# A change to a kernel

A Trainium2 kernel in raw Bass. Each change is traced through the code before it is run; then its result is given, and at the end why.

## The inputs

From the reference program:

~~~python
D_MODEL = 1024
BATCH = 1
SEQ = 1024
DEPTH = 1
DEC_BATCH = 8
DEC_SEQ = 4
PAST_LEN = 2048
PAGE_SIZE = 128
N_HEADS = 8
HEAD_DIM = 64
ATT_WIDTH = N_HEADS * HEAD_DIM
CONV_GROUPS = 8
CONV_GROUP_CH = 64
CONV_CH = CONV_GROUPS * CONV_GROUP_CH
CONV_WIDTH = 3
D_FF = 4 * D_MODEL
Q_BLOCK = 128
EPS = 1e-6
N_MOD = 6
SB_SCALE = 1.0 / math.sqrt(HEAD_DIM)
SB_BIAS_INIT = -8.0
IN_SPLITS = (ATT_WIDTH,) * 3 + (CONV_CH,) * 3 + (D_MODEL,) * 2
IN_WIDTH = sum(IN_SPLITS)
IN_OFFSETS = np.cumsum(IN_SPLITS)[:-1].tolist()
kernel_name = "stickbreak_shortconv_gated_hybrid_step"
_drawn_inputs = setup_inputs
def setup_inputs(seed: int = 0) -> dict:
    key = jax.random.key(seed)
    ks = jax.random.split(key, 24)
    n_pages = PAST_LEN // PAGE_SIZE
    n_used = DEC_BATCH * n_pages
    n_phys = n_used + max(1, n_used // 4)
    f32 = jnp.float32
    nrm = lambda k, s, scale: jax.random.normal(k, s, f32) * scale
    page_table = jax.random.permutation(ks[7], n_phys)[:n_used].reshape(DEC_BATCH, n_pages).astype(jnp.int32)
    return {
        "x_prompt": nrm(ks[0], (BATCH, SEQ, D_MODEL), 1.0),
        "x_sample": nrm(ks[1], (DEC_BATCH, DEC_SEQ, D_MODEL), 1.0),
        "c_prompt": nrm(ks[2], (BATCH, D_MODEL), 1.0),
        "c_sample": nrm(ks[3], (DEC_BATCH, D_MODEL), 1.0),
        "cache_k": nrm(ks[4], (DEPTH, n_phys, PAGE_SIZE, N_HEADS, HEAD_DIM), 1.0),
        "cache_v": nrm(ks[5], (DEPTH, n_phys, PAGE_SIZE, N_HEADS, HEAD_DIM), 1.0),
        "state_conv": nrm(ks[6], (DEPTH, DEC_BATCH, CONV_WIDTH - 1, CONV_CH), 1.0),
        "page_table": page_table,
        "rms_g1": 1.0 + nrm(ks[8], (DEPTH, D_MODEL), 0.02),
        "rms_g2": 1.0 + nrm(ks[9], (DEPTH, D_MODEL), 0.02),
        "w_ada": nrm(ks[10], (DEPTH, D_MODEL, N_MOD * D_MODEL), 0.2 * D_MODEL ** -0.5),
        "b_ada": nrm(ks[11], (DEPTH, N_MOD * D_MODEL), 0.01),
        "w_in": nrm(ks[12], (DEPTH, D_MODEL, IN_WIDTH), D_MODEL ** -0.5),
        "q_norm_g": 1.0 + nrm(ks[13], (DEPTH, HEAD_DIM), 0.02),
        "k_norm_g": 1.0 + nrm(ks[14], (DEPTH, HEAD_DIM), 0.02),
        "sb_bias": SB_BIAS_INIT + nrm(ks[22], (DEPTH, N_HEADS), 0.1),
        "conv_w": nrm(ks[15], (DEPTH, CONV_WIDTH, CONV_CH), CONV_WIDTH ** -0.5),
        "conv_b": nrm(ks[16], (DEPTH, CONV_CH), 0.01),
        "w_att_out": nrm(ks[17], (DEPTH, ATT_WIDTH, D_MODEL), ATT_WIDTH ** -0.5),
        "w_conv_out": nrm(ks[18], (DEPTH, CONV_CH, D_MODEL), CONV_CH ** -0.5),
        "w_o": nrm(ks[19], (DEPTH, D_MODEL, D_MODEL), D_MODEL ** -0.5),
        "w_mlp1": nrm(ks[20], (DEPTH, D_MODEL, D_FF), D_MODEL ** -0.5),
        "w_mlp2": nrm(ks[21], (DEPTH, D_FF, D_MODEL), D_FF ** -0.5),
    }
def setup_inputs(seed=0):
    import zlib
    import numpy as np
    out = dict(_drawn_inputs(seed))
    spreads = {}
    factors = {'cache_k': 8.0,
     'cache_v': 8.0,
     'rms_g2': 8.0,
     'b_ada': 2.856,
     'q_norm_g': 8.0,
     'k_norm_g': 2.93,
     'sb_bias': 8.0,
     'conv_b': 64.0,
     'w_att_out': 8.0,
     'state_conv': 5.905}
    for name, (base, spread) in spreads.items():
        noise = np.random.default_rng([zlib.crc32(name.encode()), seed]).standard_normal(out[name].shape)
        drawn = base * np.exp(spread * noise) if base else spread * noise
        out[name] = __import__('jax').numpy.asarray(drawn.astype(out[name].dtype))
    for name, factor in factors.items():
        out[name] = (out[name] * factor).astype(out[name].dtype)
    return out
~~~

## The kernel

This version passes the check below. Parts that the changes do not touch are left out, as marked.

~~~python
from contextlib import ExitStack
from collections import namedtuple
import numpy as np
import concourse.bass as bass
from concourse import mybir
F32 = mybir.dt.float32
F32R = mybir.dt.float32r
I32 = mybir.dt.int32
ALU = mybir.AluOpType
ACT = mybir.ActivationFunctionType
ds = bass.ds
P = 128
# ... lines 13 to 55 left out
Group = namedtuple("Group", "kind u c bank eng at before")
# ... lines 57 to 123 left out
        both = banks if kind == "s" else (banks[(n - self.base) % len(banks)],)
        before = sorted({self.held[x] for x in both if x in self.held})
# ... lines 126 to 186 left out
        before = u - 6 if u in (12, 13) else 0 if u == 4 else u - 2
# ... lines 188 to 198 left out
    return PLAN.mlp0 + max(i + 1 for i, x in enumerate(HALVES) if x.u == u)
def tiles_before(p):
    return 6 * min(p, PLAIN) + 4 * max(p - PLAIN, 0)
Tile = namedtuple("Tile", "n block half at")
TILES = {1: Tile(0, 0, 0, 1), 4: Tile(1, 1, 1, 2), 5: Tile(2, 0, 1, 1), 6: Tile(3, 1, 0, 0)}
T_AT = {GROUP_OF["m1", 0, 0, 0] + 3 + n: n for n in range(6)}
T_AT.update({GROUP_OF["m2", 0, d, 2]: n for d, n in ((1, 6), (3, 7), (5, 8), (6, 9), (7, 10))})
T_AT[GROUP_OF["s", PLAIN, 1]] = 11
T_HIGH = {GROUP_OF["m1", 1, 1, 1]: 0, GROUP_OF["m1", 1, 1, 2]: 2, GROUP_OF["m2", 0, 0, 2]: 1, GROUP_OF["m2", 0, 6, 2]: 3}
T_NTH = {0: 1, 2: 2, 1: 3, 3: 4}
Step = namedtuple("Step", "p i c n final")
STEPS = []
for _p in range(NPAIR):
    for _i in range(8):
        for _c in range((8 - _i + 3) // 4):
            _n = min(512, SEQ - P * _i - 512 * _c)
            STEPS.append(Step(_p, _i, _c, _n, P * _i + 512 * _c + _n == SEQ))
NSTEP = len(STEPS)
ITEMS = [(g, j) for g in (0, 1) for j in range(-1, PAGES)]
NITEM = len(ITEMS)
TICKS = 51
MIX0 = PLAN.phase["mix"][0]
DENSE_A, DENSE_B, ITEM_AT, TURN_AT, ADA_AT, ADA_TURN_AT = {}, {}, {}, {}, {}, {}
def ticks():
    g, m, n = MIX0, 0, 16
    end = PLAN.phase["merge"][0]
    for k in range(TICKS):
        if g < end:
            DENSE_A[k] = g
            g += 1
        if g < end and (k % 8 in (0, 1, 3, 4, 6) or k >= NSTEP):
            DENSE_B[k] = g
            g += 1
        if k % 4 != 3 and m < NITEM:
            ITEM_AT[k] = m
            m += 1
        if k in ITEM_AT and m > 1:
            TURN_AT[k] = m - 2
        elif m == NITEM and m - 1 not in TURN_AT.values():
            TURN_AT[k] = m - 1
        if k % 3 != 0 and n < 48:
            ADA_AT[k] = n
            ADA_TURN_AT[k + 1] = n
            n += 1
# ... lines 243 to 249 stand in the diff
for _k in range(TICKS):
    if _k in DENSE_A:
        PLACE_OF_GROUP[DENSE_A[_k]] = place(_k, "dense_a")
    if _k in DENSE_B:
        PLACE_OF_GROUP[DENSE_B[_k]] = place(_k, "dense_b")
def raw_order():
    out = [("dense", u) for u in range(14)]
    middle = [(PLACE_OF_GROUP[PLAN.free_at(u) - 1], "dense", u) for u in range(14, 40)]
    middle += [(place(k, "ada"), "ada", m) for k, m in ADA_AT.items()]
    late = [("dense", u) for u in range(40, len(PLAN.where))]
    return out + [(a, b) for _, a, b in sorted(middle)] + late
RAW = raw_order()
RAW_OF = {x: i for i, x in enumerate(RAW)}
NRAW = 3
ADA_FIRST = [m for b in range(DB) for m in (b, DB + b)]
ADA_ORDER = ADA_FIRST + [m for kind, m in RAW if kind == "ada"]
ADA_NTH = {m: i for i, m in enumerate(ADA_ORDER)}
def kv_order():
    out = []
    for k in range(TICKS):
        if k in ITEM_AT and ITEMS[ITEM_AT[k]][1] >= 0:
            out.append(("k", ITEM_AT[k], place(k, "sscore")))
        if k in TURN_AT and ITEMS[TURN_AT[k]][1] >= 0:
            out.append(("v", TURN_AT[k], place(k, "sav")))
    return out
KV = kv_order()
KV_OF = {x[:2]: i for i, x in enumerate(KV)}
NKV = 3
def load_order():
    first = RAW_OF["dense", 14]
    late = RAW_OF["dense", 40]
    out = []
    for i, x in enumerate(RAW):
        if first <= i < late + NRAW:
            kind, n = RAW[i - NRAW]
            if kind == "dense":
                at = PLACE_OF_GROUP[PLAN.free_at(n) - 1] if n >= 14 else -1
            else:
                at = place([k for k, m in ADA_AT.items() if m == n][0], "ada") if n >= 16 else -1
            out.append((at, 0, i))
    for i, (_, _, _) in enumerate(KV):
        out.append((KV[i - NKV][2] if i >= NKV else -1, 1, i))
    return sorted(out)
def program(nc, a):
    ctx = ExitStack()
    with ctx:
# ... lines 296 to 352 left out
        xt = inw("xt", [P, DB, T], F32, at=W)
        wvH = inw("wvH", [P, DB, ATT], F32R, at=sets_at)
        wvL = inw("wvL", [P, DB, ATT], F32R, at=ring_at + 8192)
        rst = inw("rst", [P, T], F32, at=up_at)
        hs = inw("hs", [P, DB, NS], F32, at=gt_at)
        pair = [inw(f"pair{s}", [P, 2, P], F32, at=gt_at + 1024 * (s + 1)) for s in (0, 1)]
        sqx = [put(f"sqx{b}", [P, T], F32, at=hid0 + 4 * T * (DB + b)) for b in range(DB)]
        pre_at = [act8_at + 4 * T * b for b in (7, 6, 0, 1, 2, 3, 4, 5)] + [at_at, at_at + 4096] + [ring_at + 4096 * b for b in range(6)]
        pre = [put(f"pre{n}", [P, 1024], F32, at=at) for n, at in enumerate(pre_at)]
        wxH, wxL = put("wxH", [P, 1024], F32R, at=pre_at[0]), put("wxL", [P, 1024], F32R, at=pre_at[1])
        qsq = [inw(f"qsq{s}", [P, CH], F32, at=at_at + 1408 * s) for s in (0, 1)]
        qrs = [inw(f"qrs{s}", [P, CH], F32, at=at_at + 1408 * (2 + s)) for s in (0, 1)]
        qsqH = inw("qsqH", [P, 2, CH], F32R, at=gt_at)
        qsqL = inw("qsqL", [P, 2, CH], F32R, at=gt_at + 8 * CH)
        oyH = inw("oyH", [P, DB, T], F32R, at=W)
        oyL = inw("oyL", [P, DB, T], F32R, at=W + 4 * DB * T)
        h2H = inw("h2H", [P, DB, T], F32R, at=W)
        h2L = inw("h2L", [P, DB, T], F32R, at=W + 4 * DB * T)
        top[0] = W + 8 * DB * T
        hid_at = (hid0 + 24 * T * 2, top[0])
        sc = [inw(f"sc{s}", [P, CH], F32) for s in range(3)]
        sq = [inw(f"sq{s}", [P, CH], F32) for s in (0, 1)]
        rst2 = inw("rst2", [P, T], F32)
        hs2 = inw("hs2", [P, DB, NS], F32)
        top[0] = hid_at[1] + 16 * T
        smp = [inw(f"smp{s}", [P, NS], F32) for s in (0, 1)]
        s3_at = top[0]
        s3 = inw("s3", [P, 512], F32)
        rel = [put(f"rel{s}", [P, CH], F32, at=tables_at + 4 * CH * s) for s in (0, 1)]
        rsq = [put("rsq0", [P, CH], F32, at=tables_at + 8 * CH), put("rsq1", [P, CH], F32, at=s3_at)]
        acc = (rel[0], rel[1], rsq[0])
        part = [put(f"part{n}", [P, 2, SUB], F32, at=tables_at + 8 * SUB * n if n < 2 else cT_at) for n in range(3)]
        y_samp = put("y_samp", [P, DB, NS], F32, at=ones_at)
        mixH = put("mixH", [P, DB, T], F32R, at=hid0)
        mixL = put("mixL", [P, DB, T], F32R, at=hid0 + 4 * DB * T)
        hidH = [put(f"hidH{s}", [P, 2, T], F32R, at=hid_at[s]) for s in (0, 1)]
        hidL = [put(f"hidL{s}", [P, 2, T], F32R, at=hid_at[s] + 8 * T) for s in (0, 1)]
        tH = [put(f"t{n + 1}H", [P, 4, HALF], F32R, at=hid0 + 16 * T * n) for n in range(3)]
        tL = [put(f"t{n + 1}L", [P, 4, HALF], F32R, at=hid0 + 16 * T * n + 8 * T) for n in range(3)]
        tH.append(h2H[:, 0:4, HALF:T])
        tL.append(h2L[:, 0:4, HALF:T])
        tu = [put(f"t{n + 1}u", [P, 4, HALF], F32, at=hid0 + 16 * T * n) for n in range(3)]
        tf = [put(f"t{n + 1}f", [P, 4, HALF], F32, at=hid0 + 16 * T * n + 8 * T) for n in range(3)]
        tu.append(put("t4u", [P, DB, T], F32, at=W)[:, 0:4, HALF:T])
# ... lines 397 to 403 stand in the diff
            return small[:, b + lo:e if hi is None else b + hi]
        def tb(name, rows=P, lo=0, hi=None):
            b, e = TABLES[name]
            return tables[0:rows, b + lo:e if hi is None else b + hi]
        ident = tb("ident")
        gate_dram = nc.dram_tensor("gate_scratch", (16, P, T), F32).ap()
        yc_dram = nc.dram_tensor("yc_scratch", (CB, P, T), F32).ap()
        S = {n: ctx.enter_context(nc.semaphore(n)) for n in """
            small_in tables_in x_in0 x_in1 x_in2 x_in3 x_in4 x_in5 x_in6 x_in7 consts raw_in0 raw_in1 raw_in2 split pool_step wv_done
            ada_in0 ada_in1 ada_in2 ada_in3 ada_in4 ada_in5 ada_in6 ada_in7 ada_in8 ada_in9 ada_in10 ada_in11 ada_in12
            ada_in13 ada_in14 ada_in15 squares_added csig c_ready split_high gain_ready squares_in_acc ada_copied ada_turned conv_first squares rms_done rstd dense_done bank_dve bank_act dve_step act_step
            ada_done mods_done scaled h_hi h_lo h_sample head_ready qk_sq qk_sq_hi qk_sq_lo qk_sum qk_rs qk_ready kout vout
            z_done beta_done scan_done a_done at_done at_out0 at_out1 av_done o_out
            qb_ready s_z s_beta s_scan s_a s_t s_at s_av s_osel s_g s_o
            kv_in0 kv_in1 kv_in2 spill0 spill1 conv_ready yc_ready tail_ready tail_out
            yc_in split_hi split_lo gate_in0 gate_in1 gate_in2 gate_in3 t1_done mix_add mix_hi mix_lo
            x1_done squares2 rms2_done rstd2 scaled2 h2_hi h2_lo weight_sums t_sum t_hi t_lo hid_sq hid_hi hid_lo y_ready y_out
        """.split()}
        block = ctx.enter_context(nc.Block())
        def chunk(c):
            return slice(c * CH, (c + 1) * CH)
        samp = slice(SEQ, T)
        first_cols = (slice(0, 2 * CH), slice(2 * CH, SEQ))
        QK_N = 24
        V0 = PLAN.phase["v"][0]
        MERGE0, WO0, MLP0 = (PLAN.phase[n][0] for n in ("merge", "wo", "mlp"))
        def two_banks(g):
            return psum[:, GROUPS[g].bank:GROUPS[g].bank + 2, 0:SUB]
        def hid_tile(t, p, j):
            at = HALF * TILES[j].half
            return t[p % 2][:, TILES[j].block, at:at + HALF].rearrange("p (a n) -> p a n", a=2)
        def place_of(i, n=512):
            at = slice(512 * (i % 2), 512 * (i % 2) + n)
            return wh[i // 2 % 2][:, at], wl[i // 2 % 2][:, at]
        def source_of(i, n=512):
            x = HALVES[i]
            if x.what == "S3":
                return s3[:, 0:n]
            at = 512 if x.what in (1, "A12", "S4", "A22") else 0
            return raw[RAW_OF["dense", x.u] % NRAW][:, at:at + n]
        def quarter(which, n, half):
            return (h2H, h2L)[which][:, 4 * n:4 * n + 4, HALF * half:HALF * half + HALF]
        def gate_place(x, part):
            return act8[:, 2 * ((x - 1) % 4) + part, :] if x else gt[part][:, :]
# ... lines 448 to 450 left out
        def _(sp):
            sp.dma_start(small[:, :], a["small"]).then_inc(S["small_in"], 16)
            def load_raw(i):
                kind, n = RAW[i]
                if i >= NRAW:
# ... lines 456 to 458 left out
                    else:
                        sp.wait_ge(S["ada_done"], ADA_NTH[m] + 1)
# ... lines 461 to 497 left out
            sp.wait_ge(S["z_done"], 2 * NSTEP)
# ... lines 499 to 546 left out
        def _(pool):
# ... lines 548 to 601 left out
            for k in range(TICKS):
                if k < NSTEP:
# ... lines 604 to 645 left out
        def _(pe):
# ... lines 647 to 666 left out
            def dense(g, src_h, src_l, kts=range(DB), within=None):
# ... lines 668 to 670 left out
                three(bank[GROUPS[g].bank][:, 0:CH],
                      [(*wcols(u, kt), src_h[:, kt, chunk(c)], src_l[:, kt, chunk(c)]) for kt in kts], within)\
                    .then_inc(S["dense_done"], 1)
            def ada(m, out):
                n = ADA_NTH[m]
# ... lines 676 to 678 left out
                else:
                    i = RAW_OF["ada", m]
# ... lines 681 to 687 left out
            for b in range(0, DB, 2):
                pe.wait_ge(S["squares_added"], b // 2 + 1)
                for c in range(NCH):
                    mm = pe.matmul(bank[c][:, 0:CH], ones[:, :], sqx[b][:, chunk(c)], start=b == 0, stop=b == DB - 2)
# ... lines 692 to 694 left out
            def first_units(kt, groups):
                pe.wait_ge(S["h_lo"], 2 * kt + 1)
                for g in groups:
                    u, c = GROUPS[g].u, GROUPS[g].c
                    out = bank[GROUPS[g].bank][:, 0:CH]
# ... lines 700 to 705 left out
            for kt in range(DB + 2):
# ... lines 707 to 711 left out
                if kt < DB:
                    if kt >= 2:
                        pe.wait_ge(S["mods_done"], 2 * kt - 2)
                    for x, m in enumerate((kt, DB + kt)):
                        ada(m, bank[6 + kt % 2][:, P * x:P * x + P])
                if kt >= 2:
                    first_units(kt - 2, (3, 4, 5))
                if kt < DB:
                    pe.wait_ge(S["ada_copied"], kt + 1)
                    for x in (0, 1):
                        mm = pe.matmul(bank[6 + kt % 2][:, 256 + 16 * x:256 + 16 * x + 9], pair[kt % 2][:, x, :], sm("sel9"), start=True, stop=True)
                    mm.then_inc(S["ada_turned"], 1)
            pe.wait_ge(S["h_sample"], 1)
            pe.wait_ge(S["mods_done"], 16)
            def head_sums(g):
                pe.wait_ge(S["qk_sq_lo"], g + 1)
                if g >= 2:
                    pe.wait_ge(S["qk_rs"], g - 1)
                pe.matmul(bank[6 + g % 2][:, 0:CH], head_r[:, :], qsqH[:, g % 2, :], start=True, stop=False)
                pe.matmul(bank[6 + g % 2][:, 0:CH], head_r[:, :], qsqL[:, g % 2, :], start=False, stop=True)\
                    .then_inc(S["qk_sum"], 1)
            for g in range(6, QK_N):
                dense(g, hH, hL)
                if g == 6:
                    pe.wait_ge(S["head_ready"], 1)
                if g >= 6:
                    head_sums(g - 6)
            pe.wait_ge(S["split"], 12)
            for t in range(9):
                g = V0 + t
                rows = P if t < 8 else NS
                release(g)
                three(bank[GROUPS[g].bank][0:rows, :],
                      [(hH[:, kt, t * P:t * P + rows], hL[:, kt, t * P:t * P + rows], wvH[:, kt, :], wvL[:, kt, :])
                       for kt in range(DB)]).then_inc(S["dense_done"], 1)
                if t < 6:
                    head_sums(QK_N - 6 + t)
            pe.wait_ge(S["qk_ready"], QK_N)
            pe.wait_ge(S["bank_dve"], evictions("mix", "d"))
            pe.wait_ge(S["bank_act"], evictions("mix", "a"))
            def scores(k):
                st = STEPS[k]
                for h in (0, 1):
                    half = slice(HD * h, HD * h + HD)
                    if k:
# ... lines 757 to 762 stand in the diff
                        pe.wait_ge(S["mods_done"], ADA_NTH[ADA_TURN_AT[k - 1]] + 1)
                    at = P * st.i + 512 * st.c
                    pe.matmul(bank[2 + h][:, 0:st.n], act8[half, st.p, P * st.i:P * st.i + P],
                              act8[half, NPAIR + st.p, at:at + st.n], start=True, stop=True).then_inc(S["z_done"], 1)
            def turn(k):
                st = STEPS[k]
                for h in (0, 1):
                    x = 2 * k + h
# ... lines 771 to 778 stand in the diff
            def values(k):
                st = STEPS[k]
                if st.c == 0 and k:
                    pe.wait_ge(S["o_out"], 8 * st.p + st.i)
                pe.wait_ge(S["at_out0"], k + 1)
                pe.wait_ge(S["at_out1"], k + 1)
                for j in range(st.n // P):
                    for h in (0, 1):
                        head = slice((2 * st.p + h) * HD, (2 * st.p + h + 1) * HD)
                        mm = pe.matmul(o_ps[HD * h:HD * h + HD, :], vsb[:, st.i + 4 * st.c + j, head], AT[h][:, j * P:(j + 1) * P],
                                       start=st.c == 0 and j == 0, stop=st.final and j == st.n // P - 1)
                        if j == st.n // P - 1:
                            mm.then_inc(S["av_done"], 1)
            def ada_turn(m, out):
                n = ADA_NTH[m]
                pe.wait_ge(S["ada_copied"], n - 7)
                pe.matmul(out[:, 0:9], ada_y[n % 2][:, :], sm("sel9"), start=True, stop=True).then_inc(S["ada_turned"], 1)
            def sample_scores(m, k):
                g, j = ITEMS[m]
                if m == 0:
                    pe.wait_ge(S["qb_ready"], 1)
                pe.wait_ge(S["beta_done"], min(2 * k + 1, 2 * NSTEP))
                if m:
                    pe.wait_ge(S["s_beta"], m)
                if j >= 0:
                    i = KV_OF["k", m]
                    pe.wait_ge(S[f"kv_in{i % NKV}"], 64 * (i // NKV + 1))
                n = NS if j < 0 else PAGE
                for p in range(NPAIR):
                    for s in range(GRP):
                        keys = act8[:, NPAIR + p, samp] if j < 0 else ring[i % NKV][:, s, p * P:(p + 1) * P]
                        mm = pe.matmul(sz_ps[32 * s:32 * s + 32, 0:n], qb[:, GRP * g + s, 32 * p:32 * p + 32], keys,
                                       start=p == 0, stop=p == NPAIR - 1, tile_position=(0, 32 * s))
                mm.then_inc(S["s_z"], 1)
# ... lines 813 to 822 stand in the diff
                pe.wait_ge(S["s_at"], m + 1)
                if j < 0:
                    if g:
                        pe.wait_ge(S["s_o"], g)
                    pe.matmul(O_ps[:, :], sAT[m % 2][0:NS, :], vsb[0:NS, 8, :], start=True, stop=False).then_inc(S["s_av"], 1)
                    return
                i = KV_OF["v", m]
                pe.wait_ge(S[f"kv_in{i % NKV}"], 64 * (i // NKV + 1))
                for s in range(GRP):
                    mm = pe.matmul(O_ps[32 * s:32 * s + 32, :], sAT[m % 2][:, 32 * s:32 * s + 32], ring[i % NKV][:, s, :],
                                   start=False, stop=j == PAGES - 1, tile_position=(0, 32 * s))
                mm.then_inc(S["s_av"], 1)
            def gather(g):
                pe.wait_ge(S["s_osel"], g + 1)
                if g:
                    pe.wait_ge(S["s_o"], g)
                for p in range(NPAIR):
                    mm = pe.matmul(g_ps[:, 16 * p:16 * p + 16], osel[:, p * P:(p + 1) * P], tb("selG"), start=True, stop=True)
                mm.then_inc(S["s_g"], 1)
            for k in range(TICKS):
                if k < NSTEP:
# ... lines 844 to 861 stand in the diff
                if k in TURN_AT:
                    sample_values(TURN_AT[k])
                    if ITEMS[TURN_AT[k]][1] == PAGES - 1:
                        gather(ITEMS[TURN_AT[k]][0])
                if 0 < k <= NSTEP:
                    values(k - 1)
            pe.wait_ge(S["at_out0"], NSTEP)
            pe.wait_ge(S["at_out1"], NSTEP)
            for g in range(MERGE0, WO0):
                c = GROUPS[g].c
                if g < MERGE0 + 2 * NCH:
                    pe.wait_ge(S["split_lo"], 2 * c + (1 if GROUPS[g].kind == "ya" else 2))
                dense(g, oyH, oyL, kts=range(4) if GROUPS[g].kind == "ya" else range(4, 8))
            def rms2(c, b):
                n = WO_ORDER.index((b, c))
                if b == 5:
                    pe.wait_ge(S["squares_in_acc"], ADD_NTH[n])
                else:
                    pe.wait_ge(S["squares2"], n + 1)
                pe.matmul(bank[5 + c][:, 0:CH], ones[:, :], acc[c][:, :] if b == 5 else sq[SQ_NTH[n] % 2][:, :],
                          start=b == 5, stop=b == 7).then_inc(S["rms2_done"], 1)
            sums_at = {(18, 4): (0, 5), (19, 4): (0, 6), (20, 4): (0, 7), (21, 4): (1, 5), (22, 4): (1, 6), (22, 7): (1, 7),
                       (23, 4): (2, 5), (25, 3): (2, 6), (25, 6): (2, 7)}
            def sums_within(n):
                return lambda kt: rms2(*sums_at[n, kt]) if (n, kt) in sums_at else None
            pe.wait_ge(S["s_o"], 2)
            for n in range(QK_N):
                if n < 6:
                    pe.wait_ge(S["mix_lo"], 20 + 2 * WO_ORDER[n][1])
                dense(WO0 + n, mixH, mixL, within=sums_within(n))
            def split_done(i):
                pe.wait_ge(S["split"], PLAN.mlp0 + i + 1)
            def m1(g):
                p, q, c = GROUPS[g].c
                i = PLAN.half_at["m1", p, q, 0]
                def ready(kt):
                    pe.wait_ge(S["h2_lo"], DB * c + (c == NCH - 1) + kt + 1)
                split_done(i + 1)
                release(g)
                three(bank[GROUPS[g].bank][:, 0:CH],
                      [(*wcols(i // 2 % 2, kt), h2H[:, kt, chunk(c)], h2L[:, kt, chunk(c)]) for kt in range(DB)],
                      sums_within(24 + g - MLP0) if g < MLP0 + 2 else None, ready if p == 0 and q == 0 else None)\
                    .then_inc(S["dense_done"], 1)
            def tokens(name):
# ... lines 906 to 910 left out
            def winograd(g):
# ... lines 912 to 918 left out
                for t in (0, 1):
                    cols = slice(SUB * t, SUB * t + SUB)
                    mm = three(bank[GROUPS[g].bank + t][:, 0:SUB],
                               [(w[:, kt * P:kt * P + P], wlow[:, kt * P:kt * P + P], y[:, kt, cols], yl[:, kt, cols]) for kt in range(4)])
                mm.then_inc(S["dense_done"], 1)
            def m2(g):
# ... lines 925 to 931 left out
                three(bank[GROUPS[g].bank][:, 0:CH],
# ... lines 933 to 942 left out
        def _(act):
# ... lines 944 to 957 left out
            def first_inverse(c):
                act.wait_ge(S["rms_done"], c + 1)
                mark(act.activation(rst[:, chunk(c)], bank[c][:, 0:CH], ACT.Ln, scale=1.0 / D, bias=eps[:, :]))
                own()
                act.activation(rst[:, chunk(c)], rst[:, chunk(c)], ACT.Exp, scale=-0.5).then_inc(S["rstd"], 1)
            def pair_copy(b):
# ... lines 964 to 966 left out
                act.activation(pair[b % 2][:, :, :].rearrange("p a n -> p (a n)"), bank[6 + b % 2][:, 0:2 * P], ACT.Copy)\
                    .then_inc(S["ada_copied"], 1)
            def first_modulations(b):
                act.wait_ge(S["ada_turned"], b + 1)
                turned = bank[6 + b % 2][:, 256:288]
                act.activation(mods[:, DB + b, :], turned[:, 16:25], ACT.Identity, scale=sm("g1", b, b + 1), bias=gain1[:, b:b + 1])\
                    .then_inc(S["mods_done"], 1)
                act.activation(mods[:, b, :], turned[:, 0:9], ACT.Identity, bias=sm("b_ada", b, b + 1)).then_inc(S["mods_done"], 1)
# ... lines 975 to 1003 left out
            def inverse_qk(g):
# ... lines 1005 to 1007 left out
                mark(act.activation(qrs[g % 2][:, :], bank[6 + g % 2][:, 0:CH], ACT.Ln, scale=1.0 / HD, bias=eps[:, :]))
# ... lines 1009 to 1015 left out
            for t in range(9):
# ... lines 1017 to 1019 left out
                act.activation(vsb[0:rows, t, :], bank[GROUPS[g].bank][0:rows, :], ACT.Copy).then_inc(S["bank_act"], 1)
# ... lines 1021 to 1031 left out
            def probability(k):
                st = STEPS[k]
                for h in (0, 1):
# ... lines 1035 to 1038 left out
                    act.activation(beta[x % 4][:, 1:st.n + 1], bank[2 + h][:, 0:st.n], ACT.Sigmoid,
                                   bias=sm("bias8", 2 * st.p + h, 2 * st.p + h + 1), scale=SCALE).then_inc(S["beta_done"], 1)
            def turned(k):
                n = STEPS[k].n
                act.wait_ge(S["at_done"], 2 * k + 2)
                if k:
                    act.wait_ge(S["av_done"], 2 * k)
                act.activation(AT[1][:, 0:n], bank[5][:, 0:n], ACT.Copy).then_inc(S["at_out1"], 1)
            def sample_probability(m):
# ... lines 1048 to 1051 left out
                act.activation(sbeta[m % 2][:, 1:n + 1], sz_ps[:, 0:n], ACT.Sigmoid, bias=sm("biasrow"), scale=SCALE)\
# ... lines 1053 to 1068 left out
                act.activation(gt[1][:, samp].rearrange("p (b t) -> p b t", b=DEC_B), us[:, :, 2:6], ACT.Identity, scale=w, bias=bias)\
                    .then_inc(S["conv_first"], 1)
            def evict(g, k):
                kind, u, c = GROUPS[g].kind, GROUPS[g].u, GROUPS[g].c
                ps = bank[GROUPS[g].bank][:, 0:CH]
                if kind == "hc":
                    act.wait_ge(S["dense_done"], g + 1)
                    act.activation(gt[0][:, chunk(c)], ps, ACT.Copy).then_inc(S["bank_act"], 1)
                elif kind == "gate":
                    n = u - 24
                    if c == 0 and n >= 2:
                        act.wait_ge(S[f"spill{n % 2}"], 16 * (n // 2 + (CB if n % 2 else 0)))
                    if c == 0 and n == 1:
                        act.wait_ge(S["spill1"], 16 * CB)
                    act.wait_ge(S["dense_done"], g + 1)
                    act.activation(gt[n % 2][:, chunk(c)], ps, ACT.Sigmoid).then_inc(S["bank_act"], 1)
                    if c == NCH - 1 and n < 14:
                        spills[k + 1] = ("gate", n, g)
                elif kind == "C" and c == NCH - 1:
                    firsts[k if DENSE_A.get(k) == g else k + 1] = ((u - 12) // 3, g)
                elif kind == "B" and c == NCH - 1:
                    spills[k + 1] = ("yc", (u - 12) // 3, g)
            def spill(what, n, g):
                if what == "gate":
                    act.wait_ge(S["bank_act"], GROUPS[g].at)
                    act.dma_start(gate_dram[n], gt[n % 2][:, :]).then_inc(S[f"spill{n % 2}"], 16)
                else:
                    act.wait_ge(S["yc_ready"], n + 1)
                    act.dma_start(yc_dram[n], gt[1][:, :]).then_inc(S["spill1"], 16)
            def split_hi(c):
                act.wait_ge(S["o_out"], 8 * NPAIR)
                act.wait_ge(S["s_o"], 2)
                act.activation(oyH[:, 0:NPAIR, chunk(c)], act8[:, 0:NPAIR, chunk(c)], ACT.Copy).then_inc(S["split_hi"], 1)
                act.wait_ge(S["yc_in"], 16 * CB)
                act.activation(oyH[:, NPAIR:DB, chunk(c)], act8[:, NPAIR:DB, chunk(c)], ACT.Copy).then_inc(S["split_hi"], 1)
            for k in range(TICKS):
                if k < NSTEP:
                    probability(k)
                if k in spills:
                    spill(*spills[k])
                if k in firsts:
                    convolve_first(*firsts.pop(k))
                if k > NSTEP:
                    split_hi(k - NSTEP - 1)
# ... lines 1113 to 1122 stand in the diff
                if k in firsts:
                    convolve_first(*firsts.pop(k))
            act.wait_ge(S["tail_ready"], 1)
            act.dma_start(a["tail"], tail[:, :, :]).then_inc(S["tail_out"], 16)
            split_hi(2)
            act.preload_act_table_set("natural_log_exp_and_others")
            for n, (b, c) in enumerate(MERGE_ORDER):
                split_high(MERGE0 + 2 * n)
                split_high(MERGE0 + 2 * n + 1)
                act.wait_ge(S["mix_add"], n + 1)
                act.activation(mixH[:, MERGE_BLOCKS[b], chunk(c)], gate_place(b, 0)[:, chunk(c)], ACT.Copy).then_inc(S["mix_hi"], 1)
            def square2(n):
                b, c = WO_ORDER[n]
                act.wait_ge(S["x1_done"], n + 1)
                out = acc[c]
                if b:
                    x = SQ_NTH[n]
                    out = sq[x % 2]
                    if x >= 2 and SQ_USERS[x - 2] in ADD_NTH:
                        act.wait_ge(S["squares_in_acc"], ADD_NTH[SQ_USERS[x - 2]])
                    elif x >= 2:
                        act.wait_ge(S["rms2_done"], SUM_NTH[SQ_USERS[x - 2]])
                act.activation(out[:, :], act8[:, b, chunk(c)], ACT.Square).then_inc(S["squares2"], 1)
            def inverse2(c):
                act.wait_ge(S["rms2_done"], 3 * c + 3)
                mark(act.activation(rst2[:, chunk(c)], bank[5 + c][:, 0:CH], ACT.Ln, scale=1.0 / D, bias=eps[:, :]))
                own()
                act.activation(rst2[:, chunk(c)], rst2[:, chunk(c)], ACT.Exp, scale=-0.5).then_inc(S["rstd2"], 1)
            seen = [0]
            def second_hi(c, blocks):
                for b in blocks:
                    seen[0] += 1
                    act.wait_ge(S["scaled2"], seen[0])
                    if b is None:
                        act.activation(h2H[:, :, samp], hs2[:, :, :], ACT.Copy).then_inc(S["h2_hi"], 1)
                        continue
                    n = CH if c < 2 else LASTP
                    act.activation(h2H[:, b, c * CH:c * CH + n], sc[(DB * c + b) % 3][:, 0:n], ACT.Identity,
                                   bias=mods[:, 24 + b, 0:1]).then_inc(S["h2_hi"], 1)
            freed = {}
            for i in range(len(HALVES)):
                freed.setdefault(PLAN.half_free(i) - 1, []).append(i)
            def half_high(g):
                for i in freed.get(g, ()):
# ... lines 1167 to 1204 left out
            def plain(g, x):
# ... lines 1206 to 1209 left out
                act.activation(rel[x % 2][:, :], bank[GROUPS[g].bank][:, 0:CH], ACT.Relu).then_inc(S["bank_act"], 1)
# ... lines 1211 to 1239 left out
        def _(dve):
# ... lines 1241 to 1269 left out
            def ada_copy(m, ps):
                n = ADA_NTH[m]
                dve.wait_ge(S["ada_done"], n + 1)
                dve.wait_ge(S["ada_turned"], max(n - 9, 8))
                cp(ada_y[n % 2][:, :], ps).then_inc(S["ada_copied"], 1)
            def modulation(m, ps):
                dve.wait_ge(S["ada_turned"], ADA_NTH[m] - 7)
# ... lines 1277 to 1315 left out
            for g in range(QK_N + 4):
                if g < QK_N:
                    dve.wait_ge(S["dense_done"], g + 1)
                    cp(qk_block(g), bank[GROUPS[g].bank][:, 0:CH]).then_inc(S["bank_dve"], 1)
# ... lines 1320 to 1342 left out
            def keep_and_scan(k):
                st = STEPS[k]
                for h in (0, 1):
                    x = 2 * k + h
                    dve.wait_ge(S["beta_done"], x + 1)
# ... lines 1348 to 1374 left out
            def turned(k):
                n = STEPS[k].n
                dve.wait_ge(S["at_done"], 2 * k + 1)
                if k:
                    dve.wait_ge(S["av_done"], 2 * k - 1)
                cp(AT[0][:, 0:n], bank[4][:, 0:n]).then_inc(S["at_out0"], 1)
            def sample_turned(m):
                g, j = ITEMS[m]
                dve.wait_ge(S["s_t"], m + 1)
                if m >= 2:
                    dve.wait_ge(S["s_av"], m - 1)
                if j < 0:
                    tt(sAT[m % 2][0:NS, :], st_ps[0:NS, :], tb("newvalid", NS, P * g, P * g + P), ALU.mult).then_inc(S["s_at"], 1)
                else:
                    cp(sAT[m % 2][:, :], st_ps[:, :]).then_inc(S["s_at"], 1)
            def out_block(k):
                st = STEPS[k]
                dve.wait_ge(S["av_done"], 2 * k + 2)
                cp(act8[:, st.p, P * st.i:P * st.i + P], o_ps).then_inc(S["o_out"], 1)
# ... lines 1394 to 1407 left out
                dve.wait_ge(S["conv_first"], 2 * cb + 2)
                mark(stt(y, up[:, 1:SEQ + 1], w(1), y, ALU.mult, ALU.add))
                mark(stt(ys, us[:, :, 1:5], w(1), ys, ALU.mult, ALU.add))
                mark(cp(tail[:, cb, 0:2], up[:, 0:2]))
                own()
                mark(stt(y, up[:, 0:SEQ], w(2), y, ALU.mult, ALU.add))
                mark(stt(ys, us[:, :, 0:4], w(2), ys, ALU.mult, ALU.add))
                ends = cp(tail[:, cb, 2:18].rearrange("p (b j) -> p b j", j=2), us[:, :, 0:2])
                if cb == CB - 1:
                    ends.then_inc(S["tail_ready"], 1)
                else:
                    mark(ends)
            def evict(g):
                kind, u, c = GROUPS[g].kind, GROUPS[g].u, GROUPS[g].c
                ps = bank[GROUPS[g].bank][:, 0:CH]
                cb = (u - 12) // 3
                if kind == "C":
                    dve.wait_ge(S["dense_done"], g + 1)
                    dve.wait_ge(S["bank_act"], GROUPS[g - NCH].at)
                    if c < NCH - 1:
                        tt(up[:, chunk(c)], ps, gt[0][:, chunk(c)], ALU.mult).then_inc(S["bank_dve"], 1)
                        return
                    mark(cp(us[:, :, 4:6], sm("hist", 16 * cb, 16 * cb + 16).rearrange("p (b j) -> p b j", j=2)))
                    mark(tt(up[:, c * CH:SEQ], ps[:, 0:LASTP], gt[0][:, c * CH:SEQ], ALU.mult))
                    tt(us[:, :, 0:4], by_sequence(ps[:, LASTP:CH]), by_sequence(gt[0][:, samp]), ALU.mult)\
                        .then_inc(S["bank_dve"], 1)
                elif kind == "B":
                    if c == 0:
                        dve.wait_ge(S["bank_dve"], GROUPS[g - 1].at)
                        convolve(cb)
                    dve.wait_ge(S["dense_done"], g + 1)
                    own()
                    tt(gt[1][:, chunk(c)], ps, gt[1][:, chunk(c)], ALU.mult).then_inc(S["bank_dve"], 1)
                    if c == NCH - 1:
                        dve.wait_ge(S["bank_dve"], GROUPS[g].at)
                        dve.sem_inc(S["yc_ready"], 1)
            def split_lo(c):
                for n, blocks in enumerate((slice(0, NPAIR), slice(NPAIR, DB))):
                    dve.wait_ge(S["split_hi"], 2 * c + n + 1)
                    tt(oyL[:, blocks, chunk(c)], act8[:, blocks, chunk(c)], f(oyH[:, blocks, chunk(c)]), ALU.subtract)\
                        .then_inc(S["split_lo"], 1)
            for k in range(TICKS):
                if k < NSTEP:
                    keep_and_scan(k)
# ... lines 1452 to 1465 stand in the diff
                    evict(DENSE_B[k])
                if k in ADA_AT:
                    ada_copy(ADA_AT[k], ada_ps)
                if k in TURN_AT and TURN_AT[k] in (PAGES, NITEM - 1):
                    sample_out(TURN_AT[k] // (PAGES + 1))
                    sample_gathered(TURN_AT[k] // (PAGES + 1))
                if 0 < k <= NSTEP and STEPS[k - 1].final:
                    out_block(k - 1)
            for c in range(NCH):
                split_lo(c)
            def merged(n):
                b, c = MERGE_ORDER[n]
                if c == 0 and b:
                    dve.wait_ge(S[f"gate_in{(b - 1) % 4}"], 32 * ((b - 1) // 4 + 1))
                if c == 0 and b == 0:
                    dve.wait_ge(S["bank_act"], evictions("merge", "a"))
                for part in (0, 1):
                    g = MERGE0 + 2 * n + part
                    x = gate_place(b, part)[:, chunk(c)]
                    dve.wait_ge(S["dense_done"], g + 1)
                    tt(x, bank[GROUPS[g].bank][:, 0:CH], x, ALU.mult).then_inc(S["bank_dve"], 1)
                dve.wait_ge(S["bank_dve"], GROUPS[MERGE0 + 2 * n + 1].at)
                x = gate_place(b, 0)[:, chunk(c)]
                tt(x, x, gate_place(b, 1)[:, chunk(c)], ALU.add).then_inc(S["mix_add"], 1)
            def merged_lo(n):
                b, c = MERGE_ORDER[n]
                dve.wait_ge(S["mix_hi"], n + 1)
                x = MERGE_BLOCKS[b]
                tt(mixL[:, x, chunk(c)], gate_place(b, 0)[:, chunk(c)], f(mixH[:, x, chunk(c)]), ALU.subtract)\
                    .then_inc(S["mix_lo"], 1)
            for n in range(NCH * DB):
                merged(n)
                if n:
                    merged_lo(n - 1)
            merged_lo(NCH * DB - 1)
            def gated_add(g, col, b, c, before, done=None):
                ps = bank[GROUPS[g].bank]
                dve.wait_ge(S["dense_done"], g + 1)
                dve.wait_ge(S["bank_dve"], before)
                x = act8[:, b, c * CH:c * CH + (CH if c < 2 else LASTP)]
                one = stt(x, ps[:, 0:CH if c < 2 else LASTP], mods[:, col, 0:1], x, ALU.mult, ALU.add)
                if c < 2:
                    one.then_inc(S["bank_dve"], 1)
                    return
# ... lines 1510 to 1629 left out
            def add_m2(g):
                p, d, c = GROUPS[g].c
                ps, gate = bank[GROUPS[g].bank], mods[:, 40 + d, 0:1]
# ... lines 1633 to 1788 left out
~~~

## The check

Each version is built for the chip and then run in the instruction-level simulator with its race detector on. The run must end, and the outputs must be finite and agree with the reference within bounds. A version can fail by a data race, a semaphore race, a deadlock, NaN or inf, wrong values, a read of memory that it has not written, or a refusal by the build. The simulator fills memory that was never written with NaN and refuses most reads of bytes that still belong to an earlier tile.

## Change 1, to the kernel above

~~~diff
--- before.py
+++ after.py
@@ -243,7 +243,7 @@
     assert g == end and m == NITEM and n == 48, (g, end, m, n)
     assert sorted(TURN_AT.values()) == list(range(NITEM)), TURN_AT
 ticks()
-SLOTS = ("scores", "dense_a", "sturn", "sscore", "turn", "dense_b", "ada", "sav", "av")
+SLOTS = ("scores", "dense_a", "sturn", "turn", "sscore", "dense_b", "ada", "sav", "av")
 def place(k, what):
     return k * len(SLOTS) + SLOTS.index(what)
 PLACE_OF_GROUP = {}
@@ -397,7 +397,7 @@
         tf.append(put("t4f", [P, DB, T], F32, at=W + 4 * DB * T)[:, 0:4, HALF:T])
         psum = ctx.enter_context(nc.psum_tensor("psum", [P, 8, 512], F32))
         bank = [psum[:, b, :] for b in range(8)]
-        sz_ps, ada_ps, st_ps, o_ps = bank[2][:, 0:P], bank[3][:, 0:P], bank[4][:, 0:P], bank[6][:, 0:P]
+        sz_ps, ada_ps, st_ps, o_ps = bank[2][:, 0:P], bank[3][:, 0:P], bank[3][:, P:2 * P], bank[6][:, 0:P]
         O_ps, g_ps = bank[7], bank[7][:, 0:64]
         def sm(name, lo=0, hi=None):
             b, e = SMALL[name]
@@ -757,6 +757,8 @@
                         pe.wait_ge(S["beta_done"], 2 * (k - 1) + h + 1)
                     if h == 0 and k - 1 in ITEM_AT:
                         pe.wait_ge(S["s_beta"], ITEM_AT[k - 1] + 1)
+                    if h == 1 and k - 1 in TURN_AT:
+                        pe.wait_ge(S["s_at"], TURN_AT[k - 1] + 1)
                     if h == 1 and k - 1 in ADA_AT:
                         pe.wait_ge(S["ada_copied"], ADA_NTH[ADA_AT[k - 1]] - 7)
                     if h == 1 and k - 1 in ADA_TURN_AT:
@@ -771,8 +773,6 @@
                     pe.wait_ge(S["a_done"], x + 1)
                     if k:
                         pe.wait_ge(S[f"at_out{h}"], k)
-                    if h == 0 and k + 1 in TURN_AT:
-                        pe.wait_ge(S["s_at"], TURN_AT[k + 1] + 1)
                     for j in range(st.n // P):
                         mm = pe.transpose(bank[4 + h][:, j * P:(j + 1) * P], beta[x % 4][:, 1 + j * P:1 + (j + 1) * P], ident)
                     mm.then_inc(S["at_done"], 1)
@@ -813,10 +813,11 @@
             def sample_turn(m, k):
                 n = NS if ITEMS[m][1] < 0 else PAGE
                 pe.wait_ge(S["s_a"], m + 1)
-                if k >= 2:
-                    pe.wait_ge(S["at_out0"], min(k - 1, NSTEP))
+                pe.wait_ge(S["beta_done"], min(2 * k + 2, 2 * NSTEP))
                 if m:
                     pe.wait_ge(S["s_at"], m)
+                if k - 1 in ADA_AT:
+                    pe.wait_ge(S["ada_copied"], ADA_NTH[ADA_AT[k - 1]] - 7)
                 pe.transpose(st_ps[0:n, :], sbeta[m % 2][:, 1:n + 1], ident).then_inc(S["s_t"], 1)
             def sample_values(m):
                 g, j = ITEMS[m]
@@ -844,18 +845,22 @@
                     scores(k)
                 if k in DENSE_A:
                     dense(DENSE_A[k], hH, hL)
+                if k in TURN_AT:
+                    sample_turn(TURN_AT[k], k)
+                if 0 < k <= NSTEP:
+                    turn(k - 1)
                 if k in ADA_TURN_AT:
                     pe.wait_ge(S["beta_done"], min(2 * k + 2, 2 * NSTEP))
+                    if k in TURN_AT:
+                        pe.wait_ge(S["s_at"], TURN_AT[k] + 1)
                     ada_turn(ADA_TURN_AT[k], ada_ps)
-                if k in TURN_AT:
-                    sample_turn(TURN_AT[k], k)
                 if k in ITEM_AT:
                     sample_scores(ITEM_AT[k], k)
-                if 0 < k <= NSTEP:
-                    turn(k - 1)
                 if k in DENSE_B:
                     dense(DENSE_B[k], hH, hL)
                 if k in ADA_AT:
+                    if k in TURN_AT:
+                        pe.wait_ge(S["s_at"], TURN_AT[k] + 1)
                     pe.wait_ge(S["mods_done"], ADA_NTH[ADA_AT[k]])
                     pe.wait_ge(S["beta_done"], min(2 * k + 2, 2 * NSTEP))
                     ada(ADA_AT[k], ada_ps)
@@ -1113,10 +1118,10 @@
                 if k in DENSE_A:
                     evict(DENSE_A[k], k)
                     split_high(DENSE_A[k])
+                if 0 < k <= NSTEP:
+                    turned(k - 1)
                 if k in ITEM_AT:
                     sample_probability(ITEM_AT[k])
-                if 0 < k <= NSTEP:
-                    turned(k - 1)
                 if k in DENSE_B:
                     evict(DENSE_B[k], k)
                     split_high(DENSE_B[k])
@@ -1452,14 +1457,14 @@
                 late = k in DENSE_A and GROUPS[DENSE_A[k]].kind == "B" and GROUPS[DENSE_A[k]].c == 0
                 if k in DENSE_A and not late:
                     evict(DENSE_A[k])
+                if k in TURN_AT:
+                    sample_turned(TURN_AT[k])
+                if 0 < k <= NSTEP:
+                    turned(k - 1)
                 if k in ADA_TURN_AT:
                     modulation(ADA_TURN_AT[k], ada_ps[:, 0:9])
-                if k in TURN_AT:
-                    sample_turned(TURN_AT[k])
                 if k in ITEM_AT:
                     sample_scan(ITEM_AT[k])
-                if 0 < k <= NSTEP:
-                    turned(k - 1)
                 if late:
                     evict(DENSE_A[k])
                 if k in DENSE_B:
~~~

### Trace

1. Hunks, in order.
 - SLOTS: "turn" moves ahead of "sscore". `place` numbers change for turn and sscore; `kv_order` uses "sscore" and "sav".
 - `st_ps` moves from bank 4 columns 0:128 to bank 3 columns 128:256 (512 bytes). `ada_ps` is bank 3 columns 0:128, and bank 3 also holds the h=1 scores.
 - `scores`: for h=1 a new wait on `s_at` for `TURN_AT[k-1]`.
 - PE `turn`: the `s_at` wait for `TURN_AT[k+1]`, which guarded bank 4, is removed.
 - `sample_turn`: `at_out0` wait removed; `beta_done` 2k+2 and `ada_copied` waits added.
 - PE loop: new order is scores, dense_a, sample_turn, turn, ada_turn, sample_scores, dense_b, ada, sample_values, values; `s_at` waits go before `ada_turn` and `ada`.
 - ACT loop: `turned` moves ahead of `sample_probability`.
 - DVE loop: `sample_turned` and `turned` move ahead of `modulation` and `sample_scan`.

2. Who uses bank 3 in tick k? PE writes scores h=1, then `sample_turn`, then `ada_turn`, then `ada`. ACT reads in `probability` h=1. DVE reads in `sample_turned`, `modulation` and `ada_copy`. Each PE write must follow the last ACT or DVE read, since a bank and quadrant shared by two engines at once collides.

3. Scores h=1 of tick k. Earlier readers are `probability(k-1)` h=1 (wait `beta_done` 2(k-1)+2), `sample_turned(TURN_AT[k-1])` (new wait `s_at` m+1), `ada_copy` of tick k-1 (`ada_copied`, n-7), and `modulation` of tick k-1 (`mods_done` n+1). Every reader has a wait.

4. `sample_turn` in tick k. `beta_done` 2k+2 covers `probability(k)` h=1. `ada_copy(k-1)` is covered by the added `ada_copied` wait. For k below NSTEP, modulation of k-1 is covered by scores(k) h=1. For k ≥ NSTEP no scores run, so is `modulation(k-1)` still reading bank 3 when `sample_turn(k)` writes? NSTEP is 4 pairs × (i=0..3 give 2 chunks, 4..7 give 1: 12) = 48. TICKS is 51.

5. Run the ada and turn schedules. ADA_AT: k%3≠0, n from 16 to 47, so 32 entries at k=1,2,4,5,...; the 32nd is k=47 (k=1,2 →2, each three ticks give two; k=46,47 are the 31st and 32nd). ADA_TURN_AT then holds k=2,3,5,6,...,47,48. ITEMS: PAGES is 16, so 2×17=34 items at k%4≠3: 11 groups of three cover k=0..42, and item 33 falls at k=44. TURN_AT: k=1 gives m-2=0 (m is 2 after the increment), and so on to turn 32 at k=44; at k=45 m==NITEM and 33 is not yet present, so TURN_AT[45]=33. Later ticks have no turn. Thus no `sample_turn` falls at k ≥ 48, and the doubt in step 4 never arises.

6. `ada_turn` in tick k writes bank 3 columns 0:9. Its own `beta_done` wait stands, and the new `s_at` TURN_AT[k]+1 covers `sample_turned` of the same tick. `ada_copied` n-7 covers the previous copy. At k=48 no score exists; `beta_done` is capped at 96, and the previous tick's modulation (k=47) precedes `ada_copy(47)` on DVE, whose `ada_copied` count is awaited. ADA_NTH[47]-7: `ada_copied` counts 8 for the first 16 (one per pair), so nth n (from 16) completes at n-7. The count matches.

7. `ada` in tick k writes columns 0:128 after modulation(k). `mods_done` ≥ ADA_NTH[ADA_AT[k]] covers all earlier modulations, including the one turned in tick k when nth is one less. If k=4, ADA_AT[4]=18 and the pending turn at k=3 was 17: `mods_done` 18. The count fits. `s_at` is waited on as well.

8. Does `start=True` destroy neighbours in bank 3? `first_mm` clears bits of the bank, not data, and `st_ps` is a single transpose that accumulates nothing. `ada` is a chain of matmuls in bank 3; nothing else writes bank 3 during it. The next PE write there is scores(k+1), while k+1 is below NSTEP. The transposed region is read before `ada` anyway.

9. Bank 4 with st_ps gone: PE `turn(k-1)` writes after `at_out0`, which DVE signals after its copy. The removed `s_at` wait guarded only `st_ps`. Is another name in bank 4 or 5? Dense groups carry `bank`, and which banks the middle phase uses sits in omitted plan lines; those placements are not altered by the diff, and bank 4 was already occupied by at tiles.

10. Bank 2: `sz_ps` is written by `sample_scores` after `beta_done` 2k+1 and `s_beta` m, unchanged.

11. SBUF hazards of the moved calls: `sAT[m%2]` is written by `sample_turned(m)` after `s_av` ≥ m-1, that is after `sample_values(m-2)`. `s_av` increments once per item, so it holds. `sbeta[m%2]` is read by `sample_turn(m)` and rewritten by `sample_probability(m+2)`; its guard lies in omitted lines 1048 to 1051. The item order is unchanged: with TURN_AT running one item behind ITEM_AT, turn m precedes item m+1 in the same tick, before and after.

12. Could the new order deadlock? PE in tick k: `sample_turn(m)` waits `s_a` m+1, produced by Pool after DVE `sample_scan(m)`. ITEM_AT gives item m in an earlier tick than TURN_AT m, for instance item 0 at k=0 and turn 0 at k=1. Its `beta_done` 2k+2 needs ACT `probability(k)`, which needs only `z_done` of scores(k), issued already, and free `beta` slots (omitted guard).
 PE `turn(k-1)` needs `a_done` 2k, from Pool `weights_a(k-1)`, after DVE `keep_and_scan(k-1)`, in tick k-1. Fine.

13. Now PE's wait before `ada_turn`: `s_at` TURN_AT[k]+1. DVE reaches `sample_turned` after `keep_and_scan(k)` (needs `beta_done`) and `evict(DENSE_A[k])`, and `late` B evictions come later. DENSE_A was issued by PE before, so DVE can proceed. `sample_turned` needs `s_av` ≥ m-1, from an earlier tick. A non-late evict of kind C waits on `bank_act` of g-3, an ACT eviction of an earlier group. These are ready.

14. DVE `turned(k-1)` now precedes `modulation(k)`. It needs `at_done` 2(k-1)+1, from PE `turn(k-1)`, which PE issues before `ada_turn(k)`. `av_done` 2(k-1)-1 comes from `values(k-2)` in tick k-1. On ACT, `turned(k-1)` needs `at_done` 2k, also issued before `sample_scores(k)`, and precedes `sample_probability(k)`. The orders match on all three engines.

15. DVE in a late tick: `evict(DENSE_A[k])` waits for `conv_first` on ACT. ACT `convolve_first` may run after `evict` and is followed by `turned`; PE needs `at_out1` only in `values`. ACT `sample_probability(k)` needs `s_z`, which PE gives after `ada_turn`, whose `s_at` DVE posts before the late evict. No ring appears.

16. `scores(k+1)` h=1 waits `s_at` TURN_AT[k]+1, produced in tick k by DVE before anything that depends on tick k+1. No ring.

17. Queue waits of `place`: does SLOTS order alter loading? `load_order` sorts by "dense_a", "dense_b", "ada", "sscore" and "sav"; their relative order is unaltered by moving turn, and turn has no entry. Load order is unchanged.

18. `sample_turn` is a fp32 transpose into bank 3 columns 128:256 with up to 128 rows; st_ps rows 0:n are read likewise as NS or all 128. A j<0 item writes NS rows and reads NS rows. Scores h=1 may have left other data there; the transpose overwrites. `identity` and operands are unchanged, so legality holds.

19. Data loss by scores h=1: does `probability(k)` read bank 3 columns 128:256 before `sample_turn(k)` writes? `beta_done` 2k+2 is waited first. Is `st_ps` read after scores(k+1)? The `s_at` wait closes that.

20. Weighing: the riskiest new access is the transpose into bank 3 beside `ada_copy` and `modulation`; it is closed by `pe.wait_ge(S["ada_copied"], ADA_NTH[ADA_AT[k - 1]] - 7)`, the `beta_done` wait, and the scores' `mods_done` wait. After tick 45 no turn remains, so the tail has no gap. Omitted guards on `beta` and `sbeta` are not moved. The forecast is a pass.

Verdict before the run: it passes the check (chance of passing: 86 in 100).

### Result

The version passed the check. It also gave the right result on a Trainium2 chip.

## Why change 1 passed

A near version failed with a data race:

~~~text
PsumBankConflict: PSUM bank conflict (core 0): DVE READ(psum) and the earlier PE WRITE(psum) both use PSUM bank 2, partitions 0-31, and nothing orders them: the earlier instruction is PE instruction #1102 and engine DVE is only synchronized with PE instructions through #1089.
Prior Instruction I-6548 :  PE Matmult out=[dt.float32@psum_set+1024:[[4096, 32], [1, 128]]] in=[dt.float32@ring0_91_set+128:[[2048, 128], [1, 128]], dt.float32@qb_84_set+32:[[1280, 128], [1, 32]]] start_tensor_calc=False stop_tensor_calc=False tile_size=(128, 32) tile_position=(0, 0) 
[cut]
~~~

From that version to this one (the hunks that bear on the fault; 2 others are left out):

~~~diff
--- before.py
+++ after.py
@@ -398,5 +398,5 @@
         psum = ctx.enter_context(nc.psum_tensor("psum", [P, 8, 512], F32))
         bank = [psum[:, b, :] for b in range(8)]
-        sz_ps, ada_ps, st_ps, o_ps = bank[2][:, 0:P], bank[3][:, 0:P], bank[2][:, P:2 * P], bank[6][:, 0:P]
+        sz_ps, ada_ps, st_ps, o_ps = bank[2][:, 0:P], bank[3][:, 0:P], bank[3][:, P:2 * P], bank[6][:, 0:P]
         O_ps, g_ps = bank[7], bank[7][:, 0:64]
         def sm(name, lo=0, hi=None):
@@ -758,5 +758,5 @@
                     if h == 0 and k - 1 in ITEM_AT:
                         pe.wait_ge(S["s_beta"], ITEM_AT[k - 1] + 1)
-                    if h == 0 and k - 1 in TURN_AT:
+                    if h == 1 and k - 1 in TURN_AT:
                         pe.wait_ge(S["s_at"], TURN_AT[k - 1] + 1)
                     if h == 1 and k - 1 in ADA_AT:
@@ -844,11 +846,13 @@
                 if k in DENSE_A:
                     dense(DENSE_A[k], hH, hL)
-                if k in ADA_TURN_AT:
-                    pe.wait_ge(S["beta_done"], min(2 * k + 2, 2 * NSTEP))
-                    ada_turn(ADA_TURN_AT[k], ada_ps)
                 if k in TURN_AT:
                     sample_turn(TURN_AT[k], k)
                 if 0 < k <= NSTEP:
                     turn(k - 1)
+                if k in ADA_TURN_AT:
+                    pe.wait_ge(S["beta_done"], min(2 * k + 2, 2 * NSTEP))
+                    if k in TURN_AT:
+                        pe.wait_ge(S["s_at"], TURN_AT[k] + 1)
+                    ada_turn(ADA_TURN_AT[k], ada_ps)
                 if k in ITEM_AT:
                     sample_scores(ITEM_AT[k], k)
@@ -856,4 +860,6 @@
                     dense(DENSE_B[k], hH, hL)
                 if k in ADA_AT:
+                    if k in TURN_AT:
+                        pe.wait_ge(S["s_at"], TURN_AT[k] + 1)
                     pe.wait_ge(S["mods_done"], ADA_NTH[ADA_AT[k]])
                     pe.wait_ge(S["beta_done"], min(2 * k + 2, 2 * NSTEP))
~~~

The weak point is the bank that `st_ps` shares. Once PE has transposed into it, no PE write may enter that bank and quadrant until DVE `sample_turned` has read it.

The near version had `bank[2][:, P:2 * P]`, beside `sz_ps`. The reported write is at `psum_set+1024`, which is bank 2 column 0, and takes `ring0` and `qb`: a `sample_scores` matmul. The DVE read is likely `sample_turned`, since the message names only `psum`. In tick k PE issues `sample_turn` and then `sample_scores`, which waits on `beta_done`, `s_beta` and `kv_in`, never on `s_at` for that tick's turn. Disjoint columns do not help. The message and the Trainium skill's PSUM page agree that a bank and quadrant shared by two engines with nothing to order them conflicts.

Here `st_ps` is `bank[3][:, P:2 * P]`, so `sample_scores` writes another bank. The later printed PE writers of bank 3 are held: `ada_turn` and `ada` by `pe.wait_ge(S["s_at"], TURN_AT[k] + 1)`, and the next h = 1 scores by `TURN_AT[k - 1] + 1`. In the kernel before the change `st_ps` lay in bank 4, which `sample_scores` does not write, and `turn` held an `s_at` wait.

The trace in hindsight. Steps 2, 3, 6 and 7 decide it: they list bank 3's printed writers and readers and find the `s_at`, `ada_copied` and `mods_done` waits.

Two false lines. The first is in step 1: "`sample_turned` and `turned` move ahead of `modulation` and `sample_scan`". `sample_turned` already stood before `sample_scan`; only `turned` passes both. The second is in step 15: "PE needs `at_out1` only in `values`". PE `turn` also waits on it, by `pe.wait_ge(S[f"at_out{h}"], k)` at h = 1, and so does PE after the loop. The count that `turn(k)` needs comes from ACT `turned(k-1)`, one tick earlier, so the step's conclusion stands.

Recounted and right: 48 steps, 34 items, last turn at tick 45, ada ticks ending at 47, ada turns at 48.

Steps resting on left-out lines include 9 (dense banks), 11 (`sbeta` guard), 12 (the `beta` guard, and that Pool posts `a_done` and `s_a`), 15 (the `s_z` wait). The pass settles that no deadlock or reported race arises from these in the simulator; the chip run was right as well.

To carry over. When a PSUM tile moves into a bank with other users, list every later PE write to that bank and quadrant, whatever its columns, and find for each one a wait that orders it and the read of the tile.
